# A change to a kernel

A Trainium2 kernel in raw Bass. Each change is traced through the code before it is run; then its result is given, and at the end why.

## The inputs

From the reference program:

~~~python
D_MODEL = 1024
BATCH = 1
SEQ = 256
DEPTH = 1
HEAD_DIM = 64
N_HEADS_MIX = 8
BRANCH_WIDTH = N_HEADS_MIX * HEAD_DIM
N_BRANCHES = 3
IDX_HEADS = 16
IDX_DIM = 64
TOPK_MAX = 256
Q_BLOCK = 128
D_FF = 4 * D_MODEL
LN_EPS = 1e-5
DEEPNORM_ALPHA = (2.0 * DEPTH) ** 0.25
DEEPNORM_BETA = (8.0 * DEPTH) ** -0.25
FORGET_BIAS_MEAN = 3.0
IN_SIZES = (
    BRANCH_WIDTH, BRANCH_WIDTH, BRANCH_WIDTH,
    IDX_HEADS * IDX_DIM, IDX_DIM, IDX_HEADS,
    BRANCH_WIDTH, BRANCH_WIDTH, BRANCH_WIDTH,
    N_HEADS_MIX,
    BRANCH_WIDTH, BRANCH_WIDTH, BRANCH_WIDTH,
    N_BRANCHES * D_MODEL,
)
V_SECTIONS = (2, 8, 12)
IN_COLS = sum(IN_SIZES)
CHUNK = 64
EPS = 1e-6
HG_HEADS = 8
HG_DK = 128
HG_DV = D_MODEL // HG_HEADS
HG_WIDTH_K = HG_HEADS * HG_DK
HG_WIDTH_V = HG_HEADS * HG_DV
GDN_QK_HEADS = 8
GDN_V_HEADS = 16
GDN_DK = 128
GDN_DV = 128
GDN_WIDTH_K = GDN_QK_HEADS * GDN_DK
GDN_WIDTH_V = GDN_V_HEADS * GDN_DV
CONV_K = 4
D_FF_2 = 2816
IN_WIDTH = sum(IN_SIZES_2)
def setup_inputs(seed=0):
    out = dict(first_inputs(seed))
    for name, value in second_inputs(seed + 1).items():
        if name != "x":
            out[name + "_2"] = value
    return out
def setup_inputs(seed=0):
    import zlib
    import numpy as np
    out = dict(_drawn_inputs(seed))
    spreads = {}
    factors = {'b_forget': 59.528,
     'hgrn_lb_logits_2': 3.314,
     'hgrn_out_norm_2': 4.25,
     'gdn_out_norm_2': 3.673,
     'ffn2_norm_2': 3.152}
    for name, (base, spread) in spreads.items():
        noise = np.random.default_rng([zlib.crc32(name.encode()), seed]).standard_normal(out[name].shape)
        drawn = base * np.exp(spread * noise) if base else spread * noise
        out[name] = __import__('jax').numpy.asarray(drawn.astype(out[name].dtype))
    for name, factor in factors.items():
        out[name] = (out[name] * factor).astype(out[name].dtype)
    return out
~~~

## The kernel

This version passes the check below. Parts that the changes do not touch are left out, as marked.

~~~python
from contextlib import ExitStack
import concourse.bass as bass
from concourse import mybir
ALU = mybir.AluOpType
ACT = mybir.ActivationFunctionType
AX_X = mybir.AxisListType.X
F32 = mybir.dt.float32
F32R = mybir.dt.float32r
I32 = mybir.dt.int32
ds = bass.ds
P = 128
T = 256
TT = T // P
D = 1024
KT = D // P
HD = 64
NH = 8
BW = NH * HD
# ... lines 19 to 33 left out
SIZES = (BW, BW, BW, IDXH * HD, HD, IDXH, BW, BW, BW, NH, BW, BW, BW, 3 * D)
# ... lines 35 to 38 left out
VH = 2 * GH
# ... lines 40 to 44 left out
LEVELS = 7
# ... lines 46 to 64 left out
def emit(nc, ctx, a, out):
    def sb(name, shape, dt=F32):
        return ctx.enter_context(nc.sbuf_tensor(name, shape, dt))
    def sem(name):
        return ctx.enter_context(nc.semaphore(name))
# ... lines 70 to 77 left out
    ident = sb("ident", [P, P])
# ... lines 79 to 81 left out
    lmask = sb("lmask", [P, 7, P])
    lmask_t = sb("lmask_t", [P, 7, P])
# ... lines 84 to 87 left out
    class Carver:
        def __init__(self):
            self.at = 0
        def __call__(self, n):
            self.at += n
            assert self.at <= ARENA, self.at
            return arena[:, self.at - n:self.at]
    def grid(ap, **sizes):
        names = " ".join(sizes)
        return ap.rearrange(f"p ({names}) -> p {names}", **sizes)
# ... lines 98 to 131 left out
    spare.at = ARENA - 2560
# ... lines 133 to 135 left out
    late.at = 24 * T + 64
# ... lines 137 to 145 left out
    keep.at = ARENA - 320
# ... lines 147 to 153 left out
    late_end = late.at
    mix = Carver()
    gates2 = grid(mix(16 * T), n=GH, b=2, t=T)
    o_h = grid(mix(GH * T), n=GH, t=T)
    hq, hk, hf, hb = (mix(T) for _ in range(4))
    dd = grid(mix(2 * T), b=2, t=T)
    kqd = grid(mix(2 * T), b=2, t=T)
    eh, hr = dd[:, 0, :], kqd[:, 0, :]
    sct = mix(3 * P)
    hv = grid(mix(T), i=TT, c=P)
    hsg = mix(T)
    hsq, hrs = mix(T), mix(T)
    hvt = hsq
    gbc = grid(mix(4 * P), i=TT, e=2, c=P)
    raw = grid(mix(4 * (T + 4)), n=4, t=T + 4)
    acc = grid(mix(4 * T), n=4, t=T)
    eg = raw.rearrange("p n t -> p (n t)")[:, 0:4 * T]
    cwt = grid(mix(4 * CONV), j=CONV, n=4)
    beta, nbeta = (grid(mix(TT * VH), i=TT, h=VH) for _ in range(2))
    gdec, gam = (grid(mix(TT * VH), i=TT, h=VH) for _ in range(2))
    gmx = mix(VH)
    abx = grid(mix(TT * 2 * VH), i=TT, h=2 * VH)
    ab_t = hrs
    abn = grid(mix(TT * VH), i=TT, h=VH)
    bst, nbst, gst = (grid(mix(4), i=TT, e=2) for _ in range(3))
    gmst = mix(2)
    vsd = grid(mix(4 * P), i=TT, e=2, c=P)
    lt = grid(mix(6 * P), e=2, k=3 * P)
    nt = grid(mix(4 * P), i=TT, e=2, c=P)
    mt = grid(mix(2 * P), e=2, c=P)
# ... lines 184 to 189 stand in the diff
    assert mix.at <= ARENA - 320 and late_end <= ARENA - 320, (mix.at, late_end)
    fin_row = rows[:, 0, :]
    gain1, gain_mix, gain2 = mrg, mrg2, mrg
    G = ctx.enter_context(nc.psum_tensor("G", [P, 2, 512], F32))
    M = ctx.enter_context(nc.psum_tensor("M", [P, 6, 512], F32))
    def ffbank(r):
        return G[:, r, :] if r < 2 else M[:, 5, :]
    def halved(ap, l, side):
        return ap.rearrange("p (n h s) -> p n h s", h=2, s=1 << l)[:, :, side, :]
    def packed(ap, l):
        return ap.rearrange("p (n s) -> p n s", s=1 << l)
    def halved4(x, l, side):
# ... lines 202 to 207 stand in the diff
    par_loaded = sem("par_loaded")
    rows_loaded = sem("rows_loaded")
    gains_loaded = sem("gains_loaded")
    y_first, y_half = sem("y_first"), sem("y_half")
    summed0, half_summed, summed1 = sem("summed0"), sem("half_summed"), sem("summed1")
    normed0, half_normed, normed1 = sem("normed0"), sem("half_normed"), sem("normed1")
    ln_centred, ln_scaled = sem("ln_centred"), sem("ln_scaled")
    ln_rstd = [sem(f"ln_rstd{i}") for i in range(TT)]
    rms_rstd = [sem(f"rms_rstd{i}") for i in range(TT)]
    w_loaded = [sem(f"w_loaded{s}") for s in range(RING)]
    slot_passed = sem("slot_passed")
    waited = sem("waited")
    hi_ready = sem("hi_ready")
# ... lines 221 to 227 left out
        sem(n) for n in ("fg_ready", "fln_ready", "logf_ready", "cum_done", "c_ready"))
# ... lines 229 to 232 left out
        sem(n) for n in ("z_done", "sp_ready", "lom_ready", "later_done", "lb_ready", "ex_ready", "stick_ready"))
# ... lines 234 to 243 left out
        sem(n) for n in ("branch_used", "mrg_ready", "mh_ready", "ml_ready"))
    var_ready = sem("var_ready")
    ffr_ready, hh_ready, h_ready = (sem(n) for n in ("ffr_ready", "hh_ready", "h_ready"))
    stored = sem("stored")
    yh_used = sem("yh_used")
    vecs_loaded, vec_done, vec_ready = (sem(n) for n in ("vecs_loaded", "vec_done", "vec_ready"))
    ab_ready, abln_ready, g_ready, gsum_done, lb_exp = (
        sem(n) for n in ("ab_ready", "abln_ready", "g_ready", "gsum_done", "lb_exp"))
    hpv_done, hsq_ready, hss_done, hrs_ready, hfin, eh_ready, qk_ready = (
        sem(n) for n in ("hpv_done", "hsq_ready", "hss_done", "hrs_ready", "hfin", "eh_ready", "qk_ready"))
    f_ready, lnf_ready, dd_ready, lev_exp, wl_ready, lev_done, sc_used, hvt_done, hv_ready = (
        sem(n) for n in ("f_ready", "lnf_ready", "dd_ready", "lev_exp", "wl_ready", "lev_done", "sc_used", "hvt_done",
                         "hv_ready"))
    conv_ready, act_ready, sq_ready, ss_done, rs_ready, vt_done, v_ready, gbc_ready, gam_done, lt_pre, lt_ready = (
        sem(n) for n in ("conv_ready", "act_ready", "sq_ready", "ss_done", "rs_ready", "vt_done", "v_ready",
# ... lines 259 to 266 stand in the diff
        sem(n) for n in ("gsq_ready", "gss_done", "grs_ready", "og_ready", "ogh_ready", "ogl_ready"))
    gate_tanh, gate2_tanh = sem("gate_tanh"), sem("gate2_tanh")
    ohh_ready, ohl_ready, ym_ready, ymh_ready, yml_ready = (
        sem(n) for n in ("ohh_ready", "ohl_ready", "ym_ready", "ymh_ready", "yml_ready"))
    block = ctx.enter_context(nc.Block())
    w_in = a["w_in"][0].rearrange("(k p) c -> p k c", p=P)
    w_br = a["w_branch"][0].rearrange("i (k p) c -> i p k c", p=P)
    w_out = a["w_out"][0].rearrange("(k p) c -> p k c", p=P)
    w_f1 = a["w_ff1"][0].rearrange("(k p) c -> p k c", p=P)
    w_f2 = a["w_ff2"][0].rearrange("(k p) c -> p k c", p=P)
    w_up1, w_down1, w_in2, w_bh, w_bg, w_out2, w_up2, w_down2 = (
        a[name][0].rearrange("(k p) c -> p k c", p=P) for name in (
            "ffn1_w_in_2", "ffn1_w_out_2", "w_in_2", "w_branch_hgrn_2", "w_branch_gdn_2", "w_out_2",
# ... lines 280 to 287 left out
    def _(sp):
        def slot_free(c):
# ... lines 290 to 292 left out
            sp.sem_inc(slot_passed, 1)
# ... lines 294 to 310 left out
        for lo_, col, n in ((0, O_KI, HD), (HD, O_KI, HD + IDXH), (P + IDXH, O_FG, NH)):
# ... lines 312 to 412 left out
    def _(pool):
        b = [0]
        def done(ins):
            b[0] += 1
            ins.then_inc(built, 1)
        def settle():
            pool.wait_ge(built, b[0])
        def blocks02(ap):
            return ap.rearrange("p (b c) -> p b c", b=3)[:, 0:3:2, :]
        done(nc.gpsimd.memset(ident[:], 0.0))
        done(nc.gpsimd.memset(ones[:], 1.0))
        settle()
        done(nc.gpsimd.affine_select(out=ident[:], in_=ident[:], pattern=[[-1, P]], compare_op=ALU.not_equal,
                                     fill=1.0, base=0, channel_multiplier=1))
        done(nc.gpsimd.memset(tri[:], 1.0))
        done(nc.gpsimd.memset(below[:], 1.0))
        done(nc.gpsimd.memset(caus, 0.0))
        done(nc.gpsimd.memset(strict, 1.0))
        done(nc.gpsimd.memset(eps[:, 0:1], LN_EPS))
        done(nc.gpsimd.memset(eps[:, 1:2], RMS_EPS))
        for h in range(NH):
            done(nc.gpsimd.memset(slopes[:, h:h + 1], -(2.0 ** (-8.0 * (h + 1) / NH))))
        done(nc.gpsimd.memset(lmask[:], 0.0))
        done(nc.gpsimd.memset(lmask_t[:], 0.0))
        settle()
        done(nc.gpsimd.affine_select(out=tri[:], in_=tri[:], pattern=[[1, P]], compare_op=ALU.is_ge,
                                     fill=0.0, base=0, channel_multiplier=-1))
        done(nc.gpsimd.affine_select(out=below[:], in_=below[:], pattern=[[-1, P]], compare_op=ALU.is_gt,
                                     fill=0.0, base=0, channel_multiplier=1))
        done(nc.gpsimd.affine_select(out=blocks02(caus), in_=blocks02(caus), pattern=[[0, 2], [-1, P]],
                                     compare_op=ALU.is_ge, fill=NEG, base=0, channel_multiplier=1))
        done(nc.gpsimd.affine_select(out=blocks02(strict), in_=blocks02(strict), pattern=[[0, 2], [1, P]],
                                     compare_op=ALU.is_gt, fill=0.0, base=0, channel_multiplier=-1))
        done(nc.gpsimd.iota(dist[:, 0:P], pattern=[[-1, P]], base=0, channel_multiplier=1,
                            allow_small_or_imprecise_dtypes=True))
        done(nc.gpsimd.iota(dist[:, P:3 * P], pattern=[[-1, T]], base=P, channel_multiplier=1,
                            allow_small_or_imprecise_dtypes=True))
        def level(l):
            sz = 1 << l
            nb = P // (2 * sz)
            right = lmask[:, l, :].rearrange("p (n h s) -> p n h s", h=2, s=sz)[:, :, 1, :]
            left = lmask_t[:, l, :].rearrange("p (n h s) -> p n h s", h=2, s=sz)[:, :, 0, :]
            for view, base in ((right, 0), (left, -sz)):
                done(nc.gpsimd.memset(view, 1.0))
                settle()
                done(nc.gpsimd.affine_select(out=view, in_=view, pattern=[[-2 * sz, nb], [0, sz]],
                                             compare_op=ALU.is_ge, fill=0.0, base=base, channel_multiplier=1))
                settle()
                done(nc.gpsimd.affine_select(out=view, in_=view, pattern=[[2 * sz, nb], [0, sz]],
                                             compare_op=ALU.is_ge, fill=0.0, base=sz - 1 - base, channel_multiplier=-1))
        for l in range(LEVELS):
# ... lines 464 to 471 left out
    def _(act):
        def settle():
            nc.scalar.drain()
        def split(base, i=0, step=0):
# ... lines 476 to 481 left out
            if isinstance(c, int) and c == 0:
                nc.scalar.activation(small_cols(w_hi), small_cols(w_raw), ACT.Copy).then_inc(hi_ready, 1)
            else:
                nc.scalar.activation(w_hi[:, slot, :], w_raw[:, slot, :], ACT.Copy).then_inc(hi_ready, 1)
        def x_hi(n):
            for i in range(TT):
                for h in range(2):
                    act.wait_ge(xt_done, 4 * n + 2 * i + h + 1)
                    nc.scalar.activation(xa_hi[:, 4 * h:4 * h + 4, P * i:P * i + P], x_half(i, h), ACT.Copy).then_inc(xh_ready, 1)
# ... lines 491 to 509 left out
        def gate_copy(c, bank, tile):
            act.wait_ge(gemm_done, c + 1)
            nc.scalar.activation(gates[:, ds(tile, 2), :].rearrange("p n t -> p (n t)"), G[:, bank, :],
                                 ACT.Copy).then_inc(evac[bank], 1)
# ... lines 514 to 527 left out
        def pt_copy(n, bank, dst, p):
            act.wait_ge(pt_done[n], p + 1)
            nc.scalar.activation(dst, M[:, bank:bank + 2, 0:3 * P], ACT.Copy).then_inc(pt_ready[n], 1)
        def o_hi(n, bank, p):
            act.wait_ge(o_done[n], p + 1)
            nc.scalar.activation(xb_hi[:, ds(4 * n + p, 1), :].rearrange("p k t -> p (k t)"),
                                 M[:, bank, 0:T], ACT.Copy).then_inc(oh_ready[n], 1)
# ... lines 535 to 559 left out
        with act.Fori(0, 2) as half:
            for i in range(3):
                own = gates[:, ds(8 * i + half * 4, 4), :].rearrange("p n t -> p (n t)")
                nc.scalar.activation(own, own, ACT.Tanh, scale=0.5).then_inc(gate_tanh, 1)
                split(c0 + i + RING, half, 3)
            act.wait_ge(mrg_ready, half + 1)
            nc.scalar.activation(xa_hi[:, ds(half * 4, 4), :].rearrange("p k t -> p (k t)"), mrg,
                                 ACT.Copy, scale=0.5).then_inc(mh_ready, 1)
# ... lines 568 to 576 left out
        def ln_scale(n):
            act.wait_ge(ln_centred, n)
            settle()
            nc.scalar.activation(tmp[:, 0, :], tmp[:, 0, :], ACT.Copy, scale=stat[:, 34:35]).then_inc(ln_scaled, 1)
# ... lines 581 to 590 left out
        def ff_hi(r, turn):
            act.wait_ge(evac[r], EV_FF[r] + turn + 1)
            nc.scalar.activation(xb_hi[:, 2 * r:2 * r + 2, :].rearrange("p k t -> p (k t)"), ffs[:, r, :],
                                 ACT.Copy).then_inc(hh_ready, 1)
# ... lines 595 to 632 left out
        def ffn(c0, ev):
            def hidden(c, i, step, n, turn, tile):
# ... lines 635 to 637 left out
                nc.scalar.activation(xb_hi[:, tile, :], ffn_h[:, n, :], ACT.Copy).then_inc(hh_ready, 1)
# ... lines 639 to 683 left out
        def head(i, gemm, main):
# ... lines 685 to 691 left out
            def level_exp(l):
                if not main:
                    return
                act.wait_ge(dd_ready, l + (i - 1) * 8)
                buf = dd[:, l % 2, :]
                if l == 8:
                    nc.scalar.activation(buf[:, 0:P], buf[:, 0:P], ACT.Exp, scale=-1.0)
                    nc.scalar.activation(buf[:, P:T], hb[:, P:T], ACT.Exp).then_inc(lev_exp, 1)
                    return
                half = buf.rearrange("p (n h s) -> p n h s", h=2, s=1 << (l - 1))
                nc.scalar.activation(half[:, :, 0, :], half[:, :, 0, :], ACT.Exp, scale=-1.0)
                nc.scalar.activation(half[:, :, 1, :], half[:, :, 1, :], ACT.Exp).then_inc(lev_exp, 1)
            def z_copy(l):
# ... lines 705 to 712 stand in the diff
                act.wait_ge(hfin, k1)
                nc.scalar.activation(xa_hi[:, k0:k1, :], o_h[:, k0:k1, :], ACT.Copy).then_inc(ohh_ready, 1)
# ... lines 715 to 725 stand in the diff
            level_exp(3)
            y_copy(1)
            z_copy(2)
            split_j(0)
            level_exp(4)
            y_copy(2)
            z_copy(3)
            level_exp(5)
            y_copy(3)
            z_copy(4)
# ... lines 736 to 741 stand in the diff
            z_copy(6)
            level_exp(8)
            if main:
                act.wait_ge(wl_ready, i * 8)
            if gemm:
                chunk_done(2)
                nc.scalar.activation(eh, G[:, 1, T:2 * T], ACT.Exp, scale=-1.0).then_inc(eh_ready, 1)
                act.wait_ge(conv_ready, i + 1)
                nc.scalar.activation(acc, acc, ACT.Silu).then_inc(act_ready, 1)
                nc.scalar.activation(hq, G[:, 1, 0:T], ACT.Silu).then_inc(evac[1], 1)
            if main:
                act.wait_ge(evac[1], EV_HEADS[1] + 3 + (i - 1) * 3)
                nc.scalar.activation(hsg, hsg, ACT.Silu)
                act.wait_ge(evac[0], EV_HEADS[0] + 3 + (i - 1) * 3)
                nc.scalar.activation(sgz, sgz, ACT.Silu).then_inc(gate_ready, 1)
                own = gates2[:, ds(i - 1, 1), :, :].rearrange("p n b t -> p (n b t)")
                nc.scalar.activation(own, own, ACT.Tanh, scale=0.5).then_inc(gate2_tanh, 1)
# ... lines 759 to 762 left out
            if main:
# ... lines 764 to 771 left out
            if main:
# ... lines 773 to 781 left out
            if main:
                act.wait_ge(go_done, i)
                nc.scalar.activation(zi, M[:, 5, :].rearrange("p (i e c) -> p i e c", i=TT, e=2), ACT.Square).then_inc(gsq_ready, 1)
            split_j(3)
            if gemm:
                chunk_done(3)
                nc.scalar.activation(gates2[:, ds(i, 1), :, :].rearrange("p n b t -> p (n b t)"), G[:, 0, :], ACT.Copy
                                     ).then_inc(evac[0], 1)
            if gemm:
                act.wait_ge(vt_done, i + 1)
                nc.scalar.activation(vsd, M[:, 2, :].rearrange("p (i e c) -> p i e c", i=TT, e=2), ACT.Copy).then_inc(v_ready, 1)
                act.wait_ge(lt_pre, i + 1)
                nc.scalar.activation(lt, lt, ACT.Exp).then_inc(lt_ready, 1)
            if not gemm:
                split(FIRST["yh"] + RING)
            if main:
                act.wait_ge(gss_done, i)
                nc.scalar.activation(xi, M[:, 4, :].rearrange("p (i e c) -> p i e c", i=TT, e=2), ACT.Ln, scale=1.0 / P,
                                     bias=eps[:, 1:2])
                settle()
                nc.scalar.activation(xi, xi, ACT.Exp, scale=-0.5).then_inc(grs_ready, 1)
            if not gemm:
                split(FIRST["yh"] + 1 + RING)
            if main:
                act.wait_ge(og_ready, i)
                nc.scalar.activation(xb_hi[:, ds(i * 2 - 2, 2), :].rearrange("p k t -> p (k t)"),
                                     zi.rearrange("p i e c -> p (i e c)"), ACT.Copy).then_inc(ogh_ready, 1)
# ... lines 809 to 815 stand in the diff
                nc.scalar.activation(hv.rearrange("p i c -> p (i c)"), M[:, 1, 0:T], ACT.Copy).then_inc(hv_ready, 1)
        head(0, True, False)
        with act.Fori(1, GH) as i:
            head(i, True, True)
        head(GH, False, True)
        for c in range(FIRST["yh"] + 2, FIRST["wout2"] - 4):
            split(c + RING)
        for u in range(4):
            act.wait_ge(ym_ready, 2 * u + 2)
            nc.scalar.activation(xa_hi[:, 2 * u:2 * u + 2, :], o_h[:, 2 * u:2 * u + 2, :], ACT.Copy).then_inc(ymh_ready, 1)
            split(FIRST["wout2"] - 4 + u + RING)
        c0 = FIRST["wout2"]
# ... lines 828 to 840 left out
    def _(dve):
        v = nc.vector
        def settle():
            v.drain()
# ... lines 845 to 880 left out
        v.tensor_tensor(fgx, wi[:, :, IDXH:SMALL], bfor.unsqueeze(1).to_broadcast([P, TT, NH]), ALU.add)
# ... lines 882 to 941 left out
        def pair_copy(j, p, q_t, k_t):
            dve.wait_ge(gemm_done, c0 + j + 1 + p * 6)
            bank = (c0 + j) % 2
            v.tensor_scalar(q_t, G[:, bank, 0:T], HD ** -0.5, None, ALU.mult)
# ... lines 946 to 962 left out
        def both(ap):
            return ap.unsqueeze(1).to_broadcast([P, 2, ap.shape[-1]])
        for n in range(3):
            dve.sem_inc(ol_ready[n], 1)
        with dve.Fori(0, PAIRS) as p:
            v.tensor_copy(fbc, log_f[:, :, ds(p * 2, 2)].unsqueeze(3).to_broadcast([P, TT, 2, P])).then_inc(fbc_ready, 1)
# ... lines 969 to 1184 left out
        v.tensor_tensor(abx[:, :, 0:VH], abx[:, :, 0:VH], ab2[:, 1, :].unsqueeze(1).to_broadcast([P, TT, VH]), ALU.add)
# ... lines 1186 to 1189 left out
        v.scalar_tensor_tensor(out=gdec, in0=gdec, scalar=-1.0, in1=ab2[:, 0, :].unsqueeze(1).to_broadcast([P, TT, VH]),
                               op0=ALU.mult, op1=ALU.mult).then_inc(g_ready, 1)
        v.tensor_scalar(nbeta, beta, -1.0, None, ALU.mult)
        v.memset(zi, 0.0)
# ... lines 1194 to 1196 left out
        def delta_out(i):
            dve.wait_ge(grs_ready, i)
            v.scalar_tensor_tensor(out=zi.rearrange("p i e c -> p (i e c)"), in0=M[:, 5, :], scalar=vec[:, V_GN:V_GN + 1],
                                   in1=xi.rearrange("p i e c -> p (i e c)"), op0=ALU.mult, op1=ALU.mult)
            settle()
            v.tensor_tensor(zi.rearrange("p i e c -> p (i e c)"), zi.rearrange("p i e c -> p (i e c)"),
                            sgz.rearrange("p e t -> p (e t)"), ALU.mult).then_inc(og_ready, 1)
        def delta_out_low(i):
            dve.wait_ge(ogh_ready, i)
            low_of(xb_lo[:, ds(i * 2 - 2, 2), :].rearrange("p k t -> p (k t)"), zi.rearrange("p i e c -> p (i e c)"),
# ... lines 1207 to 1209 left out
        def head(i, gemm, main):
# ... lines 1211 to 1238 left out
            def middle(l):
                if l > 2 and not main:
                    return
                if l == 8:
                    v.tensor_tensor(dd[:, 0, 0:P], hb[:, 0:P], hb[:, P - 1:P].to_broadcast([P, P]), ALU.subtract
                                    ).then_inc(dd_ready, 1)
                    return
                sz = 1 << (l - 1)
                blocks = hb.rearrange("p (n s) -> p n s", s=2 * sz)
                v.tensor_tensor(dd[:, l % 2, :].rearrange("p (n s) -> p n s", s=2 * sz), blocks,
                                blocks[:, :, sz - 1:sz].to_broadcast([P, P // sz, 2 * sz]), ALU.subtract).then_inc(dd_ready, 1)
            def decayed(l):
                if not main:
                    return
                dve.wait_ge(lev_exp, l + (i - 1) * 8)
                sz = 1 << (l - 1)
                view = [ap.rearrange("p (n h s) -> p n h s", h=2, s=sz) for ap in (kqd[:, l % 2, :], hk, hq, dd[:, l % 2, :])]
                v.tensor_tensor(view[0][:, :, 0, :], view[1][:, :, 0, :], view[3][:, :, 0, :], ALU.mult)
                v.tensor_tensor(view[0][:, :, 1, :], view[2][:, :, 1, :], view[3][:, :, 1, :], ALU.mult).then_inc(wl_ready, 1)
            def scored(l):
                if not main:
# ... lines 1260 to 1263 left out
                if l == 0:
                    v.tensor_tensor(sct[:, 0:T].rearrange("p (i c) -> p i c", i=2), ps.rearrange("p (i c) -> p i c", i=2),
                                    ident[:].unsqueeze(1).to_broadcast(both_b), ALU.mult).then_inc(sc_used, 1)
                elif l == 8:
                    v.tensor_copy(sct[:, T:3 * P], ps[:, 0:P]).then_inc(sc_used, 1)
                else:
                    dve.sem_inc(waited, 1)
                    sz = 1 << (l - 1)
                    v.copy_predicated(halved(sct[:, 0:T], l - 1, 1).rearrange("p (i n) s -> p i n s", i=TT),
                                      halved(lmask[:, l - 1, :].bitcast(I32), l - 1, 1).unsqueeze(1).to_broadcast([P, TT, HD // sz, sz]),
                                      packed(ps[:, 0:P], l - 1).rearrange("p (i n) s -> p i n s", i=TT)).then_inc(sc_used, 1)
                settle()
            def inverse(l):
# ... lines 1277 to 1293 stand in the diff
                                       op0=ALU.mult, op1=ALU.mult)
                settle()
                v.tensor_tensor(o_h[:, ds(i - 1, 1), :].rearrange("p n t -> p (n t)"), hrs, hsg, ALU.mult).then_inc(hfin, 1)
            def o_low(k, k0, k1):
                dve.wait_ge(ohh_ready, k)
                low_of(xa_lo[:, k0:k1, :], o_h[:, k0:k1, :], xa_hi[:, k0:k1, :]).then_inc(ohl_ready, 1)
            if gemm:
                v.tensor_copy(cwt[:, :, 0], conv[:, :, ds(i, 1)].rearrange("p j n -> p (j n)"))
                v.tensor_copy(cwt[:, :, 1], conv[:, :, ds(i + GH, 1)].rearrange("p j n -> p (j n)"))
                v.tensor_copy(cwt[:, :, 2:4], conv[:, :, ds(i * 2 + 2 * GH, 2)])
                v.tensor_copy(gbc, gdec[:, :, ds(i * 2, 2)].unsqueeze(3).to_broadcast([P, TT, 2, P])).then_inc(gbc_ready, 1)
            decayed(1)
            scored(0)
# ... lines 1307 to 1313 left out
            if main:
# ... lines 1315 to 1355 left out
            if main:
# ... lines 1357 to 1368 left out
            if main:
# ... lines 1370 to 1385 left out
            if main and gemm:
                hgrn_out()
            if not main:
# ... lines 1389 to 1392 left out
            if gemm:
                settle()
                v.tensor_copy(bst, beta[:, :, ds(i * 2, 2)])
                v.tensor_copy(nbst, nbeta[:, :, ds(i * 2, 2)])
# ... lines 1397 to 1399 left out
            if gemm:
                if main:
                    dve.wait_ge(go_done, i)
                dve.wait_ge(gam_done, i + 1)
                for e in range(2):
                    for (b, col, sc) in ((0, 0, gst[:, 0, e:e + 1]), (1, 1, gmst[:, e:e + 1]), (2, 1, gst[:, 1, e:e + 1])):
                        ins = v.tensor_scalar(lt[:, e, P * b:P * b + P], m4(3)[:, col, e, :], sc, 0.0, ALU.subtract, ALU.min)
                ins.then_inc(lt_pre, 1)
                w_low_j(3)
                dve.wait_ge(lt_ready, i + 1)
                diag = lt.rearrange("p e (b c) -> p e b c", b=3)[:, :, 0:3:2, :]
                v.tensor_tensor(diag, diag, tri[:].unsqueeze(1).unsqueeze(1).to_broadcast([P, 2, 2, P]), ALU.mult)
                v.tensor_copy(yi, ident[:].unsqueeze(1).unsqueeze(1).to_broadcast([P, TT, 2, P]))
                settle()
# ... lines 1414 to 1428 stand in the diff
                v.drain().then_inc(y0_ready, 1)
            if main and gemm:
                delta_out_low(i)
            if gemm:
                dve.wait_ge(lnf_ready, i + 1)
                for b in range(TT):
                    v.tensor_tensor_scan(hb[:, P * b:P * b + P], ones[:], hf[:, P * b:P * b + P], 0.0, ALU.mult, ALU.add)
                chunk_done(4)
                v.tensor_copy(hvt, G[:, 1, 0:T])
                v.tensor_copy(hsg, G[:, 1, T:2 * T]).then_inc(evac[1], 1)
                settle()
                middle(1)
# ... lines 1441 to 1486 left out
    def _(pe):
        mm = nc.tensor.matmul
# ... lines 1489 to 1508 left out
        def col_gemm(slot, bank, widths=(P, P)):
# ... lines 1510 to 1553 left out
        def transposed(src, i, h):
            for k in range(4):
                at = P * (4 * h + k)
                ins = nc.tensor.transpose(x_half(i, h)[:, k, :], src[:, i, at:at + P], ident[:])
            ins.then_inc(xt_done, 1)
        def spin(count):
            for _ in range(count):
                mm(M[:, 4, 0:512], ident[:], lmask[:, 0:4, :].rearrange("p l c -> p (l c)"), start=True, stop=True)
# ... lines 1562 to 1576 left out
        for _ in range(12):
            mm(M[:, 4, 0:P], ident[:], ident[:], start=True, stop=True)
# ... lines 1579 to 1588 left out
        def dots(u):
# ... lines 1590 to 1593 left out
            for e in range(4):
                lo_ = HD * (e % 2)
                q = qi_t[lo_:lo_ + HD, u % 2, T * (e // 2):T * (e // 2) + T]
                k = ki_t[lo_:lo_ + HD, :]
# ... lines 1598 to 1602 left out
        for i in range(TT):
            ins = nc.tensor.transpose(M[:, 4, SMALL * i:SMALL * i + SMALL], wi_t[0:SMALL, P * i:P * i + P],
                                      ident[0:SMALL, 0:SMALL])
# ... lines 1606 to 1631 left out
        def scores(n, bank, q, k, p):
            for e in range(2):
                lo_ = HD * e
                mm(M[:, bank + e, 0:P], q[lo_:lo_ + HD, 0:P], k[lo_:lo_ + HD, 0:P], start=True, stop=True)
                ins = mm(M[:, bank + e, P:3 * P], q[lo_:lo_ + HD, P:T], k[lo_:lo_ + HD, :], start=True, stop=True)
            ins.then_inc(sc_done[n], 1)
        def prob_t(n, bank, lg, p):
            pe.wait_ge(prob_ready[n], p + 1)
            for e in range(2):
                for b in range(3):
                    ins = nc.tensor.transpose(M[:, bank + e, P * b:P * b + P], lg[:, e, P * b:P * b + P], ident[:])
            ins.then_inc(pt_done[n], 1)
        def values(n, bank, v0, v1, pt):
            for e in range(2):
                o = M[HD * e:HD * e + HD, bank, 0:T]
                mm(o, v0[:, HD * e:HD * e + HD], pt[:, e, 0:T], start=True, stop=False)
                ins = mm(o[:, P:T], v1[:, HD * e:HD * e + HD], pt[:, e, T:3 * P], start=False, stop=True)
            ins.then_inc(o_done[n], 1)
        with pe.Fori(0, PAIRS) as p:
# ... lines 1651 to 1654 left out
            for e in range(2):
                lo_ = HD * e
                mm(M[:, 4 + e, 0:T], ks_t[lo_:lo_ + HD, 0:P], qs_t[lo_:lo_ + HD, :], start=True, stop=True)
                ins = mm(M[:, 4 + e, T:3 * P], ks_t[lo_:lo_ + HD, P:T], qs_t[lo_:lo_ + HD, P:T], start=True, stop=True)
# ... lines 1659 to 1721 left out
        nc.tensor.transpose(M[:, 4, 0:VECS], vec_rows[0:VECS, :], ident[0:VECS, 0:VECS])
        nc.tensor.transpose(M[:, 4, P:2 * P], conv_rows, ident[:]).then_inc(vec_done, 1)
# ... lines 1724 to 1801 left out
        def ab_turned():
            pe.wait_ge(ab_copied, 1)
            for i in range(TT):
                at = 2 * VH * i
                ins = nc.tensor.transpose(M[:, 5, at:at + 2 * VH], ab_t[0:2 * VH, P * i:P * i + P],
                                          ident[0:2 * VH, 0:2 * VH])
# ... lines 1808 to 1814 left out
        def sum_squares_g(i):
            pe.wait_ge(gsq_ready, i)
            mm(M[:, 4, :], ones[:], zi.rearrange("p i e c -> p (i e c)"), start=True, stop=True).then_inc(gss_done, 1)
        def yh_part(tile, k0, k1):
            c = FIRST["yh"] + tile // 2
            if k0 == 0:
# ... lines 1821 to 1823 left out
                elif tile in (4, 5):
                    pe.wait_ge(evac[tile - 4], EV_Y[tile - 4] + 1)
                elif tile in (6, 7):
                    pe.wait_ge(yh_used, tile - 5)
            wh, wl = cols(w_hi, c % RING), cols(w_lo, c % RING)
            at = P * (tile % 2)
            for k in range(k0, k1):
                ins = three(yh_bank(tile), (wh[:, k, at:at + P], wl[:, k, at:at + P]), (xa_hi[:, k, :], xa_lo[:, k, :]),
                            k == 0, k == KT - 1)
            if k1 == KT and tile % 2 == 1:
                ins.then_inc(gemm_done, 1)
        def early_yh(n):
            parts = [(tile, k) for tile in range(3) for k in range(GH - 1)]
            if n == 2:
# ... lines 1838 to 1845 stand in the diff
                    return early_yh(n)
                j, n = n // 4, n % 4
                slot, bank = (c0 + j) % RING, (j + 1) % 2
                if n == 0:
                    weights_ready(c0 + j + i * 6)
                    pe.wait_ge(evac[bank], EV_HEADS[bank] + j // 2 + i * 3)
                wh, wl = cols(w_hi, slot), cols(w_lo, slot)
                t = n // 2
                for k in range(4 * (n % 2), 4 * (n % 2) + 4):
                    ins = three(G[:, bank, T * t:T * t + T], (wh[:, k, P * t:P * t + P], wl[:, k, P * t:P * t + P]),
                                (xa_hi[:, k, :], xa_lo[:, k, :]), k == 0, k == KT - 1)
                if n == 3:
                    ins.then_inc(gemm_done, 1)
            def level(l):
                if not main:
# ... lines 1861 to 1864 left out
                else:
                    pe.wait_ge(wl_ready, l + (i - 1) * 8)
                    pe.wait_ge(sc_used, l + (i - 1) * 9)
                    left = right = kqd[:, l % 2, :]
                if l == 8:
                    mm(M[:, 0, 0:P], left[:, 0:P], right[:, P:T], start=True, stop=True).then_inc(lev_done, 1)
                    return
                for b in range(TT):
                    blk = slice(P * b, P * b + P)
                    if l == 0:
                        ins = mm(M[:, 0, blk], left[:, blk], right[:, blk], start=True, stop=True)
                    else:
# ... lines 1877 to 1889 stand in the diff
                if l == 1:
# ... lines 1891 to 1911 stand in the diff
                        ins = nc.tensor.transpose(M[:, 5, at:at + P], xi[:, b, e, :], ident[:])
# ... lines 1913 to 1920 stand in the diff
                inv_w(l)
                quarter(2 * l - 1)
                if not main and l == 1:
                    ab_turned()
                if 2 * l - 1 in at_quarter:
                    level(at_quarter[2 * l - 1])
            quarter(12)
# ... lines 1928 to 1934 stand in the diff
                pe.wait_ge(sc_used, i * 9)
                pe.wait_ge(hv_ready, i)
                mm(M[:, 1, 0:P], hv[:, 0, :], sct[:, 0:P], start=True, stop=True)
                mm(M[:, 1, P:T], hv[:, 1, :], sct[:, P:T], start=True, stop=False)
                mm(M[:, 1, P:T], hv[:, 0, :], sct[:, T:3 * P], start=False, stop=True).then_inc(hpv_done, 1)
            quarter(13)
            def sum_squares():
                pe.wait_ge(hsq_ready, i)
                mm(M[:, 1, T:2 * T], ones[:], hsq, start=True, stop=True).then_inc(hss_done, 1)
            if main and not gemm:
                sum_squares()
            if main:
# ... lines 1947 to 1951 left out
            if main:
                pe.wait_ge(r1_ready, i)
                for e in range(2):
                    ins = mm(M[:, 3, T + P * e:T + P * e + P], yi[:, 1, e, :], r1[:, e, :], start=True, stop=True)
# ... lines 1956 to 1960 left out
            if main and gemm:
                sum_squares()
            if main:
                pe.wait_ge(vn1_ready, i)
                for e in range(2):
                    o = M[:, 5, T * e:T * e + T]
                    mm(o, vn0[:, e, :], lt[:, e, 0:T], start=True, stop=False)
                    ins = mm(o[:, P:T], vn1[:, e, :], lt[:, e, T:3 * P], start=False, stop=True)
# ... lines 1969 to 1977 left out
            if gemm:
                pe.wait_ge(rs_ready, i + 1)
                for b in range(TT):
                    for e in range(2):
                        ins = nc.tensor.transpose(M[:, 2, T * b + P * e:T * b + P * e + P], acc[:, 2 + e, P * b:P * b + P],
                                                  ident[:])
                ins.then_inc(vt_done, 1)
            if main and gemm:
# ... lines 1986 to 1999 left out
            if gemm:
                pe.wait_ge(y0_ready, i + 1)
                for b in range(TT):
                    for e in range(2):
                        at = T * b + P * e
                        ins = nc.tensor.transpose(M[:, 4, at:at + P], yi[:, b, e, :], ident[:])
                ins.then_inc(t_done, 1)
            quarter(23)
            if gemm:
                pe.wait_ge(evac[1], EV_HEADS[1] + 3 + i * 3)
                for b in range(TT):
                    ins = nc.tensor.transpose(M[:, 1, P * b:P * b + P], hvt[:, P * b:P * b + P], ident[:])
# ... lines 2012 to 2053 left out
def kernel(**inputs):
# ... lines 2055 to 2059 left out
    for name in _INS:
        arrays[f"in_{name}"] = _np.ascontiguousarray(inputs[name])
        aps[name] = nc.dram_tensor(f"in_{name}", arrays[f"in_{name}"].shape, F32, kind="ExternalInput").ap()
# ... lines 2063 to 2066 left out
~~~

## The check

Each version is built for the chip and then run in the instruction-level simulator with its race detector on. The run must end, and the outputs must be finite and agree with the reference within bounds. A version can fail by a data race, a semaphore race, a deadlock, NaN or inf, wrong values, a read of memory that it has not written, or a refusal by the build. The simulator fills memory that was never written with NaN and refuses most reads of bytes that still belong to an earlier tile. The race detector takes semaphore waits and drains, with what follows from them, as order. Queue order serves between TensorE's matmuls and transposes, except in the row-tile case below; on another engine it does not order a compute instruction's write after an earlier compute instruction's read, whatever the distance. It also counts as data races, when nothing orders them, two engines on one PSUM bank and 32-partition quadrant, reads included; two matmuls from different row tiles of one tiling mode into one bank and quadrant; and two Pool instructions in which different Q7 cores both read or both write the same 16 partitions, the cores being counted from each operand's start partition. A wait on an engine's compute instruction covers its earlier compute instructions. Most reads of SBUF or PSUM bytes last written under another tensor's name are refused, padding included.

## Change 1, to the kernel above

~~~diff
--- before.py
+++ after.py
@@ -184,6 +184,10 @@
     xi = grid(mix(4 * P), i=TT, e=2, c=P)
     yi = grid(mix(4 * P), i=TT, e=2, c=P)
     zi = grid(mix(4 * P), i=TT, e=2, c=P)
+    xc = grid(mix(2 * P), i=TT, e=2, c=HD)
+    ntq = nt.rearrange("p i e c -> p (i e c)").rearrange("p (i h e c) -> p i h e c", i=TT, h=2, e=2)
+    yc = grid(yi.rearrange("p i e c -> p (i e c)")[:, 0:2 * P], i=TT, c=P)
+    zc = grid(zi.rearrange("p i e c -> p (i e c)")[:, 0:2 * P], h=2, i=TT, e=2, s=HD // 2)
     vn0, vn1 = (grid(mix(2 * P), e=2, c=P) for _ in range(2))
     r1 = vn1
     sgz = grid(mix(2 * T), e=2, t=T)
@@ -202,6 +206,8 @@
         return halved(x.rearrange("p i e c -> p (i e c)"), l, side).rearrange("p (x n) s -> p x n s", x=4)
     def x_half(i, h):
         return M[:, 2 * i + h, :].rearrange("p (k t) -> p k t", t=P)
+    def quad(ap, side):
+        return ap[HD * side:HD * side + HD, :, :, HD * side:HD * side + HD]
     def yh_bank(tile):
         return (G[:, 0, 0:T], G[:, 1, 0:T], M[:, 2, 0:T], M[:, 0, 0:T])[tile % 4]
     x_loaded = [sem(f"x_loaded{i}") for i in range(TT)]
@@ -259,8 +265,8 @@
                          "gbc_ready", "gam_done", "lt_pre", "lt_ready"))
     qn_ready, kq_done, y0_ready, t_done, t_ready, gate_ready = (
         sem(n) for n in ("qn_ready", "kq_done", "y0_ready", "t_done", "t_ready", "gate_ready"))
-    zz_done, zc_ready, ww_done, wt_done, xx_ready, yy_ready, yt_done = (
-        sem(n) for n in ("zz_done", "zc_ready", "ww_done", "wt_done", "xx_ready", "yy_ready", "yt_done"))
+    zz_done, zc_ready, ww_done, wt_done, xx_ready, yy_ready, yt_done, xf_ready = (
+        sem(n) for n in ("zz_done", "zc_ready", "ww_done", "wt_done", "xx_ready", "yy_ready", "yt_done", "xf_ready"))
     vn0_done, vn0_ready, cross_done, r1_ready, vn1_done, vn1_ready, go_done = (
         sem(n) for n in ("vn0_done", "vn0_ready", "cross_done", "r1_ready", "vn1_done", "vn1_ready", "go_done"))
     gsq_ready, gss_done, grs_ready, og_ready, ogh_ready, ogl_ready = (
@@ -705,8 +711,12 @@
                 if not main:
                     return
                 act.wait_ge(zz_done, l + (i - 1) * 6)
-                nc.scalar.activation(halved(zi.rearrange("p i e c -> p (i e c)"), l, 0), packed(M[:, 3, 0:T], l),
-                                     ACT.Copy).then_inc(zc_ready, 1)
+                if l < LEVELS - 1:
+                    nc.scalar.activation(zc.rearrange("p h i e s -> p h (i e s)"), M[:, 3:5, 0:P], ACT.Copy
+                                         ).then_inc(zc_ready, 1)
+                else:
+                    nc.scalar.activation(zi[HD:P, :, :, 0:HD].rearrange("p i e c -> p (i e) c"),
+                                         M[HD:P, 3, 0:T].rearrange("p (x c) -> p x c", x=4), ACT.Copy).then_inc(zc_ready, 1)
             def o_hi(k0, k1):
                 if k0 == 0:
                     act.wait_ge(gemm_done, FIRST["yh"])
@@ -715,11 +725,24 @@
             def y_copy(l):
                 if not main:
                     return
-                act.wait_ge(yt_done, l + (i - 1) * 5)
-                nc.scalar.activation(halved(yi.rearrange("p i e c -> p (i e c)"), l, 1), halved(M[:, 5, :], l, 1),
-                                     ACT.Copy).then_inc(yy_ready, 1)
+                act.wait_ge(yt_done, l + 1 + (i - 1) * 6)
+                if l == 0:
+                    nc.scalar.activation(yc.rearrange("p i c -> p (i c)"), M[:, 5, 0:T], ACT.Copy).then_inc(yy_ready, 1)
+                elif l < LEVELS - 2:
+                    nc.scalar.activation(halved(yc.rearrange("p i c -> p (i c)"), l, 1), halved(M[:, 5, 0:T], l, 1),
+                                         ACT.Copy).then_inc(yy_ready, 1)
+                else:
+                    nc.scalar.activation(yi.rearrange("p i e c -> p (i e c)"), M[:, 5, :], ACT.Copy).then_inc(yy_ready, 1)
+            def spread():
+                if not main:
+                    return
+                act.wait_ge(xx_ready, 4 + (i - 1) * 5)
+                for side in range(2):
+                    ins = nc.scalar.activation(quad(xi, side), xc[HD * side:HD * side + HD, :, :, :], ACT.Copy)
+                ins.then_inc(xf_ready, 1)
             level_exp(1)
             z_copy(1)
+            y_copy(0)
             if not gemm:
                 o_hi(0, GH - 1)
             level_exp(2)
@@ -736,6 +759,7 @@
             level_exp(6)
             y_copy(4)
             z_copy(5)
+            spread()
             split_j(1)
             level_exp(7)
             y_copy(5)
@@ -809,7 +833,10 @@
             split_j(4)
             if gemm:
                 act.wait_ge(t_done, i + 1)
-                nc.scalar.activation(xi, M[:, 4, :].rearrange("p (i e c) -> p i e c", i=TT, e=2), ACT.Copy).then_inc(t_ready, 1)
+                for side in range(2):
+                    ins = nc.scalar.activation(xc[HD * side:HD * side + HD, :, :, :],
+                                               quad(M[:, 4, :].rearrange("p (i e c) -> p i e c", i=TT, e=2), side), ACT.Copy)
+                ins.then_inc(t_ready, 1)
             split_j(5)
             if gemm:
                 act.wait_ge(hvt_done, i + 1)
@@ -1277,17 +1304,26 @@
                 if not main:
                     return
                 sz = 1 << l
-                shape = [P, 4, HD // sz, sz]
                 if l < LEVELS - 1:
+                    if l == LEVELS - 2:
+                        dve.wait_ge(xf_ready, i)
                     dve.wait_ge(ww_done, l + (i - 1) * 5)
                     dve.sem_inc(waited, 1)
-                    v.copy_predicated(halved4(xi, l, 0), halved(lmask_t[:, l, :].bitcast(I32), l, 0).unsqueeze(1).to_broadcast(shape),
-                                      packed(M[:, 4, 0:T], l).rearrange("p (x n) s -> p x n s", x=4)).then_inc(xx_ready, 1)
+                    for side in range(2):
+                        own = slice(HD * side, HD * side + HD)
+                        new = M[own, 1:5, 32 * side:32 * side + 32].rearrange("p x (n s) -> p x n s", s=sz)
+                        if l == LEVELS - 2:
+                            old = quad(xi, side)[:, :, :, 0:32].rearrange("p i e (n s) -> p (i e) n s", s=sz)
+                        else:
+                            old = halved(xc[own, :, :, :].rearrange("p i e c -> p (i e c)"), l, 0
+                                         ).rearrange("p (x n) s -> p x n s", x=4)
+                        ins = v.copy_predicated(old, halved(lmask_t[own, l, own].bitcast(I32), l, 0).unsqueeze(1)
+                                                .to_broadcast([HD, 4, 32 // sz, sz]), new)
+                    ins.then_inc(xx_ready, 1)
                 else:
                     dve.wait_ge(wt_done, i)
-                    dve.sem_inc(waited, 1)
-                    v.copy_predicated(halved4(yi, l, 1), halved(lmask[:, l, :].bitcast(I32), l, 1).unsqueeze(1).to_broadcast(shape),
-                                      packed(M[:, 5, 0:T], l).rearrange("p (x n) s -> p x n s", x=4)).then_inc(yy_ready, 1)
+                    v.tensor_copy(yi[0:HD, :, :, HD:P].rearrange("p i e c -> p (i e) c"),
+                                  M[0:HD, 5, 0:T].rearrange("p (x c) -> p x c", x=4)).then_inc(yy_ready, 1)
             def hgrn_out():
                 dve.wait_ge(hrs_ready, i)
                 v.scalar_tensor_tensor(out=hrs, in0=M[:, 1, 0:T], scalar=vec[:, V_HN:V_HN + 1], in1=hrs,
@@ -1414,15 +1450,23 @@
             if main and gemm:
                 delta_out(i)
             if gemm:
+                settle()
+                for side in range(2):
+                    v.memset(xi[HD * side:HD * side + HD, :, :, HD - HD * side:P - HD * side], 0.0)
                 dve.wait_ge(kq_done, i + 1)
                 kk = M[:, 2, 0:3 * P].rearrange("p (b c) -> p b c", b=3)
                 for e in range(2):
                     for b in range(TT):
-                        v.scalar_tensor_tensor(out=nt[:, b, e, :], in0=kk[:, 2 * b, :], scalar=nbst[:, b, e:e + 1],
-                                               in1=lt[:, e, 2 * P * b:2 * P * b + P], op0=ALU.mult, op1=ALU.mult)
+                        v.scalar_tensor_tensor(out=ntq[:, b, :, e, :], in0=kk[:, 2 * b, :].rearrange("p (h c) -> p h c", h=2),
+                                               scalar=nbst[:, b, e:e + 1],
+                                               in1=lt[:, e, 2 * P * b:2 * P * b + P].rearrange("p (h c) -> p h c", h=2),
+                                               op0=ALU.mult, op1=ALU.mult)
                 v.tensor_tensor(mt, kk[:, 1, :].unsqueeze(1).to_broadcast([P, 2, P]), lt[:, :, P:T], ALU.mult)
                 settle()
-                v.copy_predicated(yi, lmask[:, 0, :].bitcast(I32).unsqueeze(1).unsqueeze(1).to_broadcast([P, TT, 2, P]), nt)
+                for b in range(TT):
+                    v.copy_predicated(yi[:, b, :, :].rearrange("p e (h c) -> p e h c", h=2),
+                                      lmask[:, 0, :].bitcast(I32).rearrange("p (h c) -> p h c", h=2).unsqueeze(1)
+                                      .to_broadcast([P, 2, 2, HD]), ntq[:, b, :, :, :].rearrange("p h e c -> p e h c"))
                 for e in range(2):
                     ins = v.scalar_tensor_tensor(out=lt[:, e, :], in0=M[:, 3, 0:3 * P], scalar=QSCALE, in1=lt[:, e, :],
                                                  op0=ALU.mult, op1=ALU.mult)
@@ -1838,8 +1882,8 @@
                 pe.wait_ge(ohl_ready, 1)
             for tile, k in parts[EARLY[n][0]:EARLY[n][1]] if n in EARLY else ():
                 yh_part(tile, k, k + 1)
-        EARLY = {2: (0, 2), 3: (2, 4), 4: (4, 6), 5: (6, 8), 6: (8, 10), 7: (10, 12), 8: (12, 14), 9: (14, 16),
-                 10: (16, 18), 11: (18, 19), 12: (19, 20), 13: (20, 21)}
+        EARLY = {2: (0, 2), 3: (2, 4), 4: (4, 6), 5: (6, 8), 6: (8, 10), 7: (10, 12), 8: (12, 13), 9: (13, 14),
+                 10: (14, 16), 11: (16, 18), 12: (18, 20), 13: (20, 21)}
         def head(i, gemm, main):
             def quarter(n):
                 if not gemm:
@@ -1877,13 +1921,6 @@
                         ins = mm(packed(M[:, 0, HD * b:HD * b + HD], l - 1), left[:, blk], halved(right[:, blk], l - 1, 1),
                                  start=True, stop=True)
                 ins.then_inc(lev_done, 1)
-            def four(out_bank, lhs, rhs, l, side, done):
-                for b in range(TT):
-                    for e in range(2):
-                        at = P * b + HD * e
-                        ins = mm(packed(M[:, out_bank, at:at + HD], l), lhs[:, b, e, :], halved(rhs[:, b, e, :], l, side),
-                                 start=True, stop=True)
-                ins.then_inc(done, 1)
             def inv_z(l):
                 if not main:
                     return
@@ -1891,21 +1928,48 @@
                     pe.wait_ge(t_ready, i)
                 else:
                     pe.wait_ge(xx_ready, l - 1 + (i - 1) * 5)
-                four(3, nt, xi, l, 0, zz_done)
+                if l == LEVELS - 1:
+                    pe.sem_inc(waited, 1)
+                for b in range(TT):
+                    for side in range(2):
+                        if l == LEVELS - 1:
+                            ins = mm(M[HD:P, 3, P * b + HD * side:P * b + HD * side + HD], ntq[0:HD, b, 1, side, :],
+                                     xi[0:HD, b, side, 0:HD], start=True, stop=True)
+                        else:
+                            own = slice(HD * side, HD * side + HD)
+                            x = xc[own, b, :, :].rearrange("p e (n h s) -> p (e n) h s", h=2, s=1 << l)[:, :, 0, :]
+                            ins = mm(packed(M[:, 3 + side, HD * b:HD * b + HD], l),
+                                     ntq[own, b, side, :, :].rearrange("p e c -> p (e c)"), x, start=True, stop=True)
+                ins.then_inc(zz_done, 1)
             def inv_w(l):
                 if not main:
                     return
                 pe.wait_ge(zc_ready, l + (i - 1) * 6)
-                if l > 1:
-                    pe.wait_ge(yy_ready, l - 1 + (i - 1) * 6)
-                if l < LEVELS - 1:
-                    four(4, yi, zi, l, 0, ww_done)
+                pe.wait_ge(yy_ready, l + (i - 1) * 7)
+                if l == LEVELS - 1:
+                    pe.sem_inc(waited, 1)
+                for b in range(TT):
+                    for e in range(2):
+                        if l == LEVELS - 1:
+                            at = P * b + HD * e
+                            ins = mm(M[0:HD, 5, at:at + HD], zi[HD:P, b, e, 0:HD], yi[HD:P, b, e, HD:P], start=True, stop=True)
+                        else:
+                            own = slice(HD * e, HD * e + HD)
+                            ins = mm(M[:, 1 + 2 * b + e, 0:HD].rearrange("p (h s) -> p h s", h=2), yc[own, b, :],
+                                     zc[own, :, b, e, :], start=True, stop=True)
+                ins.then_inc(ww_done if l < LEVELS - 1 else wt_done, 1)
+            def inv_t(l):
+                if not main:
+                    return
+                if l == 0:
+                    pe.wait_ge(t_ready, i)
                 else:
-                    four(5, zi, yi, l, 1, wt_done)
-            def inv_t(l):
-                if not main or l == 0:
+                    pe.wait_ge(xx_ready, l + (i - 1) * 5)
+                if l < LEVELS - 2:
+                    for b in range(TT):
+                        ins = nc.tensor.transpose(M[:, 5, P * b:P * b + P], xc[:, b, :, :].rearrange("p e c -> p (e c)"), ident[:])
+                    ins.then_inc(yt_done, 1)
                     return
-                pe.wait_ge(xx_ready, l + (i - 1) * 5)
                 for b in range(TT):
                     for e in range(2):
                         at = T * b + P * e
@@ -1913,8 +1977,11 @@
                 ins.then_inc(yt_done, 1)
             at_quarter = {0: 0, 1: 1, 2: 2, 4: 3, 5: 4, 7: 5, 8: 6, 10: 7, 11: 8}
             for l in range(1, LEVELS):
-                inv_t(l - 1)
+                if l > 1:
+                    inv_t(l - 1)
                 inv_z(l)
+                if l == 1:
+                    inv_t(0)
                 quarter(2 * l - 2)
                 if 2 * l - 2 in at_quarter:
                     level(at_quarter[2 * l - 2])
@@ -1928,7 +1995,7 @@
             if not main:
                 sums_of_g()
             if main:
-                pe.wait_ge(yy_ready, i * 6)
+                pe.wait_ge(yy_ready, i * 7)
                 for e in range(2):
                     ins = mm(M[:, 3, P * e:P * e + P], yi[:, 0, e, :], vsd[:, 0, e, :], start=True, stop=True)
                 ins.then_inc(vn0_done, 1)
~~~

### Trace

1. Hunks in order.
   - Layout: `xc` (256 floats, `mix` arena), `ntq` (view of `nt`), `yc` (first 256 floats of `yi`), `zc` (first 256 floats of `zi`).
   - `quad` selects the 64x64 diagonal block of each (i, e).
   - New semaphore `xf_ready`.
   - ACT: `z_copy` reads banks 3 and 4 (l<6) or bank 3 upper partitions (l=6). `y_copy(0)` is added, `y_copy` wait becomes 6 per head. `spread` is added, and the T copy goes to `xc`.
   - DVE: `inverse` reads M banks 1 to 4 by halves, and at l=6 is a plain copy. A memset of the off-diagonal of `xi` is added, and `nt` is written through `ntq`.
   - PE: `EARLY` is rescheduled, `four` is removed, `inv_z`/`inv_w`/`inv_t` are rewritten, and the final `yy_ready` wait becomes `i * 7`.

2. Layout shapes. `xc` is 2·2·64=256=2P. `zc` is 2·2·2·32=256. `ntq` splits 512 into i=2, h=2, e=2, c=64. The arena grows by 1 KiB. ARENA is in left-out lines, so the total cannot be formed.

3. Does `inv_z(l)` for l=1..5 compute the right product? lhsT is `ntq[own, b, side]` as (e c), 64 rows by 128 columns. rhs is the left halves of `xc[own, b]`, shape (2·32/sz, sz)=64 columns. The output is `packed(M[:, 3 + side, HD*b..])`, 64 columns on 128 partitions. Partition e·64+c, column e'·32+s holds N_e^T X_e'; the cross terms e≠e' are finite and must not be selected. `M[:, 3:5, 0:P]` is fully written (b=0,1), so the ACT copy into `zc` reads nothing unwritten.

4. `inv_w(l)` takes `yc[own, b, :]` with own=e, and `zc[own, :, b, e, :]`, so only e'=e is read. `yc` comes from transposing `xc[:, b]` as (e c), hence partition e·64+c and column p. The output for bank 1+2b+e is W[p, h·32+s]. DVE reads `M[own, 1:5, 32*side:32*side+32]`, thus h=side, with x=(b,e), the order of `xc`. Shapes for l=1: old [64,4,16,2], mask [64,16,2] broadcast to [64,4,16,2], new [64,4,16,2]. For l=5: [64,4,1,32] on all three. Contraction limited to 64 rows suffices, because X has blocks of 2^l≤32 before each update. The diagonal kept in `nt` by `tri` is never used: k lies in the left half and c' in the right.

5. Level 6. Z is `M[HD:P, 3, ...]` = N[0:64, 64:128]^T X[0:64, 0:64]; `nt` is upper, so this block is the nonzero one. `z_copy(6)` writes `zi[HD:P, :, :, 0:HD]`, exactly what `inv_w(6)` reads with `yi[HD:P, ..., HD:P]`. The result in `M[0:HD, 5, 0:T]` goes to `yi[0:HD, ..., HD:P]`. The (i e) merge has strides 256 and 128, legal. Values agree with the old masked update.

6. Is the rest of `yi` right? `y_copy(5)` copies all of bank 5, the transposes of full `xi`. ACT's Ln/Exp fills `xi` with other data in each main head, so zeros are needed afterwards. In head i the DVE order is `delta_out(i)` (waits `grs_ready`), `settle()`, memset of partitions 0:64 columns 64:128 and partitions 64:128 columns 0:64. `spread` then fills the diagonal in head i+1. The lower-left of `yi` is zero and the upper-right is overwritten. The zeros survive until use, since only Ln/Exp later in that head disturbs them.

7. Counts. `yt_done`: `inv_t(0..5)` give 6; `y_copy(l)` waits l+1+(i-1)·6. `yy_ready`: six ACT increments plus one DVE give 7; `inv_w(l)` waits l+(i-1)·7, so l=1 needs `y_copy(0)`, l=6 needs `y_copy(5)`. For i=1: 1..6, final wait 7; i=8: 50..55, final 56. DVE's increment follows `wt_done`, which follows PE's wait for the sixth, and the next ACT increment follows PE's `i * 7` wait, so increments are ordered. `xx_ready` stays 5, `zc_ready` 6, `ww_done` 5, `xf_ready` 1. Whether a left-out line waits on `yy_ready` at six per head is not visible.

8. Could the new waits deadlock? PE: `inv_z(1)`, `inv_t(0)`, quarter 0, `inv_w(1)`. ACT: `z_copy(1)`, `y_copy(0)`, then `o_hi`. Both copies need only PE work already issued. `spread` waits `xx_ready` 4, which `inv_z(5)` and so `z_copy(5)` already required. DVE's level 5 waits `xf_ready`; ACT reaches it without needing level 5. No cycle appears.

9. Row tiles. Row tile 0 writes bank 3 in `inv_z`, banks 1 and 3 in `inv_w`; row tile 64 writes bank 4, then banks 2 and 4. `inv_z(6)` uses rows 0:64 into bank 3, again the same row tile. `inv_w(6)` uses rows 64:128 into bank 5, whose other writers are full-array. No bank takes both row tiles, so the rule of the Trainium skill's page "PSUM — Partial Sum Buffer" on different row tiles is kept.

10. Are banks 1 and 2 free at `inv_w(1)`? Bank 1 was last read by ACT's `hv` copy, which precedes `z_copy(1)` on ACT; PE waits `zc_ready`. DVE's `hgrn_out` read precedes `y0_ready`. Bank 2's `kk` read precedes `y0_ready`, its `vsd` read precedes `lt_ready`. The early yh tile 2 also uses bank 2: parts 14 to 20 now begin at quarter 10, after `inv_z(6)` waited `xx_ready` 5, when the last read of banks 1 to 4 by DVE's `inverse` is over. Quarter 9 is part 13, tile 1, in G. With the old table quarter 9 would have touched bank 2. The ranges cover 0..21 without gap.

11. Overlap hazards. `y_copy(l)` over `yc` follows `yt_done`, issued after `inv_w(l)`; matmuls complete in order. `y_copy(5)` over `yc` and `z_copy(6)` over `zc` likewise follow `inv_w(5)`. DVE's write to `xc` waits `ww_done`, after PE's reads. ACT's later T copy into `xc` versus ACT's own `spread` read is ordered by `t_done`, through PE's `xx_ready` and DVE's `xf_ready` wait. `z_copy(1)` over `zi` versus DVE's `delta_out_low` read: DVE's later `evac[1]` feeds PE's hvt transposes and ACT's `hvt_done` wait. DVE memset of `xi` follows `wt_done`, after PE's `xi` reads.

12. Legality. `scalar_tensor_tensor` has one PSUM input. The split predicated copies stay at [P,2,2,64]. Reading four banks in one DVE instruction is allowed ("TRN2 allows reading multiple PSUM banks" in Advanced Engine Details and Errata). Start partitions are 0 or 64, equal across SBUF inputs. Matmul outputs stay in one bank.

13. Weighing: no fault follows from the printed lines. The riskiest new access is `inv_w` writing bank 2 beside the early yh tile, closed by `10: (14, 16)` after the `xx_ready` wait; next is stale `xi` off the diagonal, closed by the memset after `settle()`. The arena total and hidden `yy_ready` waits remain unseen. A pass is forecast.

Verdict before the run: it passes the check (chance of passing: 82 in 100).

### Result

The version passed the check. It also gave the right result on a Trainium2 chip.

## Why change 1 passed

A near version failed with a data race:

~~~text
PsumBankConflict: PSUM bank conflict (core 0): DVE READ(M) and the earlier PE WRITE(M) both use PSUM bank 4, partitions 0-31, and nothing orders them: the earlier instruction is PE instruction #8106 and engine DVE is only synchronized with PE instructions through #8104.
Prior Instruction I-7931 :  PE Matmult out=[dt.float32@M_set+1024:[[3072, 128], [1, 256]]] in=[dt.float32r@xa_lo_set:[[2048, 128], [1, 256]], dt.float32r@w_hi_set+2048:[[6144, 128], [1, 128]]] start_tensor_calc=False stop_tensor_calc=False tile_size=(128, 128) tile_position=(0, 0) 
[cut]
~~~

From that version to this one:

~~~diff
--- before.py
+++ after.py
@@ -1883,6 +1883,6 @@
             for tile, k in parts[EARLY[n][0]:EARLY[n][1]] if n in EARLY else ():
                 yh_part(tile, k, k + 1)
-        EARLY = {2: (0, 2), 3: (2, 4), 4: (4, 6), 5: (6, 8), 6: (8, 10), 7: (10, 12), 8: (12, 14), 9: (14, 16),
-                 10: (16, 18), 11: (18, 19), 12: (19, 20), 13: (20, 21)}
+        EARLY = {2: (0, 2), 3: (2, 4), 4: (4, 6), 5: (6, 8), 6: (8, 10), 7: (10, 12), 8: (12, 13), 9: (13, 14),
+                 10: (14, 16), 11: (16, 18), 12: (18, 20), 13: (20, 21)}
         def head(i, gemm, main):
             def quarter(n):
~~~

The weak place is M bank 2 in the last head. `inv_w` at levels 1 to 5 now writes `M[:, 1 + 2 * b + e, 0:HD]`, and DVE's `inverse` reads `M[own, 1:5, ...]`, so bank 2 is in use until level 5's predicated copies end. The early yh tile 2 accumulates in `M[:, 2, 0:T]`. Seven parts per tile make parts 14 to 20 tile 2.

In the near version quarter 9 held `(14, 16)`. That quarter follows `inv_w(5)`, whose `ww_done` starts DVE's read. PE then wrote bank 2 with nothing ordering it against that read. The message fits: output `M_set+1024` is M bank 2, and G's two banks before M make it PSUM bank 4. The operands `xa_lo` and `w_hi` mark a yh product. The read is likely the level 5 copy on partitions 0 to 63.

Now `9: (13, 14)` stays on tile 1 in G, and `10: (14, 16)` comes after `inv_z(6)` has waited for the fifth `xx_ready` of the head, which DVE's last read increments. The code gives this order. The PSUM skill page gives the rule, two engines on one bank and quadrant, and calls it a hardware error. In the old kernel DVE's `inverse` read only M banks 4 and 5, which protected the old table.

The trace in hindsight. The forecast was right. Step 10 decided it: it placed tile 2 at parts 14 to 20, set quarter 10 after the fifth `xx_ready`, and said the old table would have touched bank 2 in quarter 9, which the near version's message bears out. One clause of step 9 is too wide: it calls the other writers of M bank 5 full-array, but `ab_turned` transposes only `2 * VH` = 32 rows into `M[:, 5, ...]` in head 0, and the earlier score matmuls into `M[:, 4 + e, ...]` use 64 rows. Its row-tile count holds for the inverse's own matmuls, and the run passed. Steps 2, 7 and 13 left the arena total and hidden `yy_ready` waits open because those lines are not printed; the pass settles both for the build and the simulator, and the correct chip result agrees. Step 8's absence of a cycle is likewise borne out.

To carry over. When a change moves an intermediate result into further PSUM banks, recount by hand every interleaved matmul schedule that borrows those banks, and check that its first write follows a wait on the last reader, not only on the producer.
